# A change to a kernel

A Trainium2 kernel in raw Bass. Each change is traced through the code before it is run; then its result is given, and at the end why.

## The inputs

From the reference program:

~~~python
D_MODEL = 1024
BATCH = 1
SEQ = 256
DEPTH = 2
GRID_W = 64
CTX_LEN = 256
LN_EPS = 1e-5
D_CONV = 512
CONV_WIDTH = 31
N_Q_HEADS = 8
N_KV_HEADS = 2
HEAD_DIM = 64
WINDOW = 128
BLOCK = 128
ROPE_BASE = 10000.0
D_ATTN = N_Q_HEADS * HEAD_DIM
D_KV = N_KV_HEADS * HEAD_DIM
N_MLSTM_HEADS = 4
MLSTM_HEAD_DIM = 128
D_MLSTM = N_MLSTM_HEADS * MLSTM_HEAD_DIM
CHUNK = 64
N_GATE_COLS = 2 * 2 * N_MLSTM_HEADS
N_BRANCHES = 3
IN_SPLITS = (2 * D_CONV, D_ATTN, D_KV, D_KV, D_MLSTM, D_MLSTM, D_MLSTM, D_MLSTM, N_GATE_COLS, N_BRANCHES * D_MODEL)
D_IN = 2 * D_CONV + D_ATTN + 2 * D_KV + 4 * D_MLSTM + N_GATE_COLS + N_BRANCHES * D_MODEL
N_EXPERTS = 16
N_GROUPS = 4
EXPERTS_PER_GROUP = N_EXPERTS // N_GROUPS
TOP_K = 2
D_EXPERT = 512
kernel_name = "hybrid_conv_swa_mlstm_moe_dit"
_drawn_inputs = setup_inputs
def setup_inputs(seed: int = 0) -> dict:
    key = jax.random.key(seed)
    ks = iter(jax.random.split(key, 40))
    f32 = jnp.float32
    def nrm(shape, scale):
        return jax.random.normal(next(ks), shape, f32) * scale
    D = D_MODEL
    beta = (8.0 * DEPTH) ** -0.25
    f_bias = jnp.linspace(3.0, 6.0, N_MLSTM_HEADS, dtype=f32)
    ig_b = nrm((DEPTH, 2, N_MLSTM_HEADS), 0.1)
    fg_b = f_bias + nrm((DEPTH, 2, N_MLSTM_HEADS), 0.1)
    return {
        "x": nrm((BATCH, SEQ, D), 1.0),
        "c": nrm((BATCH, D), 1.0),
        "ctx": nrm((BATCH, CTX_LEN, D), 1.0),
        "c_ctx": nrm((D,), 1.0),
        "ln_in_g": 1.0 + nrm((D,), 0.02),
        "ln_in_b": nrm((D,), 0.02),
        "w_router": nrm((D, N_EXPERTS), D ** -0.5),
        "b_router": nrm((N_EXPERTS,), 0.01),
        "w_mod": nrm((DEPTH, D, 6 * D), D ** -0.5),
        "b_mod": nrm((DEPTH, 6 * D), 0.02),
        "w_in": nrm((DEPTH, D, D_IN), D ** -0.5),
        "conv_w": nrm((DEPTH, CONV_WIDTH, D_CONV), CONV_WIDTH ** -0.5),
        "conv_b": nrm((DEPTH, D_CONV), 0.02),
        "conv_ln_g": 1.0 + nrm((DEPTH, D_CONV), 0.02),
        "conv_ln_b": nrm((DEPTH, D_CONV), 0.02),
        "w_a_out": nrm((DEPTH, D_CONV, D), D_CONV ** -0.5),
        "attn_sink": nrm((DEPTH, N_Q_HEADS), 0.5),
        "w_b_out": nrm((DEPTH, D_ATTN, D), D_ATTN ** -0.5),
        "mlstm_gate_b": jnp.stack([ig_b, fg_b], axis=2),
        "mlstm_norm_g": 1.0 + nrm((DEPTH, D_MLSTM), 0.02),
        "w_c_out": nrm((DEPTH, D_MLSTM, D), D_MLSTM ** -0.5),
        "w_out": nrm((DEPTH, D, D), beta * D ** -0.5),
        "ln1_g": 1.0 + nrm((DEPTH, D), 0.02),
        "ln1_b": nrm((DEPTH, D), 0.02),
        "moe_w_gu": nrm((DEPTH, N_EXPERTS, D, 2 * D_EXPERT), D ** -0.5),
        "moe_w_dn": nrm((DEPTH, N_EXPERTS, D_EXPERT, D), beta * D_EXPERT ** -0.5),
        "ln2_g": 1.0 + nrm((DEPTH, D), 0.02),
        "ln2_b": nrm((DEPTH, D), 0.02),
    }
def setup_inputs(seed=0):
    import zlib
    import numpy as np
    out = dict(_drawn_inputs(seed))
    spreads = {}
    factors = {'conv_b': 6.042,
     'conv_ln_g': 7.382,
     'conv_ln_b': 8.0,
     'attn_sink': 22.82,
     'mlstm_norm_g': 7.351}
    for name, (base, spread) in spreads.items():
        noise = np.random.default_rng([zlib.crc32(name.encode()), seed]).standard_normal(out[name].shape)
        drawn = base * np.exp(spread * noise) if base else spread * noise
        out[name] = __import__('jax').numpy.asarray(drawn.astype(out[name].dtype))
    for name, factor in factors.items():
        out[name] = (out[name] * factor).astype(out[name].dtype)
    return out
~~~

## The kernel

This version passes the check below. Parts that the changes do not touch are left out, as marked.

~~~python
from contextlib import ExitStack
import numpy as np
import concourse.bass as bass
from concourse import mybir
F32 = mybir.dt.float32
ALU = mybir.AluOpType
ACT = mybir.ActivationFunctionType
AX_X = mybir.AxisListType.X
P = 128
D = 1024
KD = D // P
DEPTH = 2
S_LAT, S_CTX = 256, 256
T = S_LAT + S_CTX
TT = T // P
D_CONV, TAPS = 512, 31
PAD = TAPS // 2
CT = D_CONV // P
NQ, NKV, DH = 8, 2, 64
NH, MH = 4, 128
WINDOW, GRID_W, ROPE_BASE = 128, 64, 10000.0
# ... lines 22 to 24 left out
ALPHA = (2.0 * DEPTH) ** 0.25
A_SCALE = DH ** -0.5
K_SCALE = MH ** -0.5
NEG = -1e30
# ... lines 29 to 31 left out
ROTATED = 7
# ... lines 33 to 36 left out
MAX_BLOCKS = 48
NO_ROW = float(16 * T)
C_A, C_Q, C_K, C_V = 0, 1024, 1536, 1664
C_MQ, C_MK, C_MV, C_MO, C_MG, C_BG = 1792, 2304, 2816, 3328, 3840, 3856
SH1, SC1, G1, SH2, SC2, G2 = 0, 8, 16, 24, 32, 40
N_MOD = 6 * KD
# ... lines 43 to 50 stand in the diff
    [(0, u) for u in range(4)],
    [(0, u) for u in range(4, 12)],
# ... lines 53 to 60 left out
def mod_group(m, u):
    return next(g for g, group in enumerate(MOD_GROUPS) if (m, u) in group)
def halves_to(g):
    return sum(len(halves) for halves in MOD_HALVES[:g + 1])
# ... lines 65 to 74 stand in the diff
    lat, ctx = (0, 2 * P), None
    if s == 0:
# ... lines 77 to 94 left out
def blocks(layer):
    tokens = token_tiles(layer) * P
    return (TOP_K * tokens - NE) // CAP + NE
def block_quads(layer):
    return (blocks(layer) + QUAD - 1) // QUAD
NORM_TILES = [TT] + [token_tiles(l) for l in range(DEPTH) for which in range(2)]
def norm_halves(w):
    return sum(NORM_TILES[:w]) // 2
def on_scalar(which, h, k, tiles):
# ... lines 104 to 109 stand in the diff
    order += [("tr1", 0, 1, k) for k in range(2)] + [("modt", 0)]
    for l in range(DEPTH):
        nt = token_tiles(l)
        order += [("tr1", l, 0, k) for k in range(KD // 2) if l]
        order += [("tr1", l, 1, k) for k in range(2, KD // 2) if l == 0]
        for j in range(CT):
# ... lines 116 to 120 left out
        order += [("mqk", l, t) for t in range(8)]
        order += [("mv", l, c, h) for c in range(2) for h in range(TT // 2)]
# ... lines 123 to 137 stand in the diff
            order += [("bm", l, i)] if i < n else []
            order += [("hv", l, i - 2, t) for t in range(nt // 2)] if 0 <= i - 2 < n else []
            order += [("st", l, i - 1, s) for s in range(TT)] if 0 <= i - 1 < n else []
            order += [("modt", 2)] if l == 0 and i == COLUMNS_UNIT else []
# ... lines 142 to 153 left out
        order += [("nat", l, t, c) for t in range(nt // 2 - 1, nt) for c in range(2)]
        order += [("g2", l, c) for c in range(nt)]
# ... lines 156 to 162 stand in the diff
    place_in_block = np.broadcast_to(np.arange(P)[None, :] % CAP, (P, P))
    token = p + P * np.arange(TT)[None, :]
    block_row = np.broadcast_to(np.concatenate([np.arange(MAX_BLOCKS), CAP * np.arange(1, QUAD * TT)])[None, :],
# ... lines 166 to 168 left out
def host_constants():
    nf = DH // 4
# ... lines 171 to 182 left out
    band = np.where((np.abs(q - k) <= WINDOW) | (k >= S_LAT), 0.0, NEG).astype(np.float32).transpose(1, 0, 2)
# ... lines 184 to 195 left out
def build(nc, a, out):
    order, place = psum_order()
    with ExitStack() as ctx:
        def sb(name, shape):
            return ctx.enter_context(nc.sbuf_tensor(name, shape, F32))
        H = sb("H", [P, TT, D])
        uT = sb("uT", [P, KD, T])
        ring = sb("ring", [P, NS, SLOT])
        arena = sb("arena", [P, KD, T])
        upad = sb("upad", [P, CT, 2, S_LAT + 2 * PAD])
        convT = sb("convT", [P, CT, T])
        qkT = sb("qkT", [P, 6, T])
        v_tok = sb("v_tok", [P, TT, NKV * DH])
# ... lines 209 to 211 left out
        yab = sb("yab", [P, 8, T])
        wgate = sb("wgate", [P, KD, P])
        wrouter = sb("wrouter", [P, KD, 32])
        ident = sb("ident", [P, P])
        perm = sb("perm", [P, P])
        before = sb("before", [P, P])
        rope = sb("rope", [P, 2, S_LAT])
        band = sb("band", [P, 2, T])
# ... lines 220 to 229 left out
        sink = sb("sink", [P, DEPTH, NQ])
        norm_g = sb("norm_g", [P, DEPTH, NH * MH])
        b_router = sb("b_router", [P, NE])
        negM_tok = sb("negM_tok", [64, T])
# ... lines 234 to 236 left out
        ones_row = sb("ones_row", [64, T])
        ones_blk = sb("ones_blk", [P, NE])
        st = sb("st", [P, TT, 12])
# ... lines 240 to 250 stand in the diff
        r_cmp = gate_cols[:, 4, :].rearrange("p (t e) -> p t e", t=TT)
        r_hi = gate_cols[:, 5, :].rearrange("p (t g e) -> p t g e", t=TT, g=NG)
# ... lines 253 to 268 left out
        us = nc.dram_tensor("us", [T, D], F32).ap()
        ys = nc.dram_tensor("ys", [T * TOP_K * QUAD, D // QUAD], F32).ap()
        cw_rows = arena[0:TAPS, 0:DEPTH, :]
        small_rows = arena[0:N_MOD + 12, 2, 0:DEPTH * P].rearrange("r (l c) -> r l c", l=DEPTH)
        c_rows = arena[0:16, 3, 0:P]
        norm_rows = arena[0:32 * DEPTH, 4, 0:P]
# ... lines 275 to 281 stand in the diff
        y_tok = [buf.rearrange("p a b -> p (a b)")[:, u * 2 * D:(u + 1) * 2 * D] for buf in (arena[:, :, :], yab[:, :, :])
                 for u in range(2)]
# ... lines 284 to 317 left out
        hid_blk = qkT[:, 3, 0:2 * P].rearrange("p (u c) -> p u c", u=2)
        hT_blk = v_tok[:, 0:2, :]
        staging = [buf[:, 2 * x:2 * x + 2, :].rearrange("p a b -> p (a b)") for buf in (yab, uT, arena) for x in range(4)]
        ln_rows = mo_tok[:, :, :, :].rearrange("p a b c -> p (a b c)")
        ln_g, ln_b = ln_rows[:, 0:D], ln_rows[:, D:2 * D]
        g_rows = [qkT[:, 4:6, :].rearrange("p a b -> p (a b)"),
                  upad[:, :, :, :].rearrange("p a b c -> p (a b c)")[:, 0:D]]
        tri_buf = upad[:, :, :, :].rearrange("p a b c -> p (a b c)")[:, 0:2 * TT * P]\
# ... lines 326 to 331 stand in the diff
        yc = qkT
        sig = mqk
        psum = [ctx.enter_context(nc.psum_tensor(f"psum{b}", [P, 512], F32)) for b in range(BANKS)]
        def sem(name):
            return ctx.enter_context(nc.semaphore(name))
        ready = [sem(f"psum_ready{b}") for b in range(ROTATED)]
        drained = [sem(f"psum_drained{b}") for b in range(ROTATED)]
# ... lines 339 to 342 left out
        setup_loaded = sem("setup_loaded")
# ... lines 344 to 353 left out
        conv_ready, sq_ready, scaled_ready, ya_ready = (sem("conv_ready"), sem("conv_squares"), sem("conv_scaled"),
                                                        sem("ya_ready"))
# ... lines 356 to 362 stand in the diff
        merged_ready = sem("merged_ready")
        out_gates_ready = sem("output_gates_ready")
# ... lines 365 to 382 left out
        def bank(*key):
            return psum[place[key][0]]
        def wait_ready(eng, *key):
            eng.wait_ge(ready[place[key][0]], place[key][1] + 1)
        def wait_bank(pe, *key):
            if place[key][1] > 0:
                pe.wait_ge(drained[place[key][0]], place[key][1])
        def wait_drained(eng, *key):
            eng.wait_ge(drained[place[key][0]], place[key][1] + 1)
        def ready_of(*key):
            return ready[place[key][0]]
        def drained_of(*key):
            return drained[place[key][0]]
# ... lines 396 to 413 left out
        for l in range(DEPTH):
# ... lines 415 to 435 left out
                    used_modulation(mod_at(l, "mv", c, h))
            for c in range(2):
# ... lines 438 to 444 stand in the diff
            for j in range(KD // 2):
# ... lines 446 to 449 left out
                used(("yab", l, j), ("yb", l, last))
# ... lines 451 to 497 left out
        SETUP, SMALL, FIRST_SMALL = 16 * len(setup), 16 * len(small), 16 * len(first_small)
        @block.sync
        def _(sp):
            def load(key):
# ... lines 502 to 504 left out
                if kind == "mod":
                    u, half = key[2:]
                    w = slot_wide(s)
                    pairs = [(w[:, 2 * g:2 * g + 2, :],
                              wmod[l][:, 4 * half + 2 * g:4 * half + 2 * g + 2, u * 512:(u + 1) * 512])
                             for g in range(2)]
                elif kind == "a":
                    j = key[2]
                    pairs = [(w8[:, :, g * P:(g + 1) * P],
                              win[l][:, :, C_A + g * D_CONV + j * P:C_A + g * D_CONV + (j + 1) * P]) for g in range(2)]
                elif kind == "v":
                    pairs = [(w8[:, 4 * g:4 * g + 4, 0:P], win[l][:, 4 * g:4 * g + 4, C_V:C_V + P]) for g in range(2)]
                elif kind == "kk":
                    copies = [(w8[:, :, (2 * g + r) * DH:(2 * g + r + 1) * DH],
                               win[l][:, :, C_K + g * DH:C_K + (g + 1) * DH]) for r in range(2) for g in range(NKV)]
                    pairs = copies[0:2]
                    for dst, src in copies[2:4]:
                        sp.dma_start(dst, src).then_inc(k_copy_loaded, 16)
                elif kind in ("q", "mqk", "mv", "mo"):
                    c0 = {"q": C_Q, "mqk": C_MQ, "mv": C_MV, "mo": C_MO}[kind] + 256 * key[2]
                    pairs = [(w8[:, 4 * g:4 * g + 4, :], win[l][:, 4 * g:4 * g + 4, c0:c0 + 256]) for g in range(2)]
                elif kind in ("bga", "bgb", "bgc"):
                    c0 = C_BG + "abc".index(kind[2]) * D + 256 * key[2]
                    pairs = [(w8[:, 4 * g:4 * g + 4, :], win[l][:, 4 * g:4 * g + 4, c0:c0 + 256]) for g in range(2)]
                elif kind == "yab":
                    c = slice(256 * key[2], 256 * key[2] + 256)
                    pairs = [(w8[:, 4 * g:4 * g + 4, :], wbr[l][g][:, :, c]) for g in range(2)]
                elif kind == "yc":
                    c = slice(256 * key[2], 256 * key[2] + 256)
                    pairs = [(w8[:, 2 * g:2 * g + 2, :], wbr[l][2][:, 2 * g:2 * g + 2, c]) for g in range(2)]
                elif kind == "out":
                    c = slice(256 * key[2], 256 * key[2] + 256)
                    pairs = [(w8[:, 4 * g:4 * g + 4, :], wout[l][:, 4 * g:4 * g + 4, c]) for g in range(2)]
# ... lines 538 to 593 left out
        def _(pool):
# ... lines 595 to 652 left out
            for dst, src in setup:
                pool.dma_start(dst, src).then_inc(setup_loaded, 16)
# ... lines 655 to 669 left out
            for h in range(2):
                pool.wait_ge(x_loaded[h], 16)
# ... lines 672 to 678 stand in the diff
                return nc.tensor.matmul(dst, lhsT, rhs, start=start, stop=stop)
            def done(ins, *key):
                ins.then_inc(ready_of(*key), 1)
            pe.wait_ge(c_rows_loaded, FIRST_SMALL)
            done(nc.tensor.transpose(bank("c")[:, 0:16], c_rows, ident[0:16, 0:16]), "c")
# ... lines 684 to 697 left out
            for l in range(DEPTH):
# ... lines 699 to 715 left out
                def modulation_columns(g):
                    pe.wait_ge(mod_kept, g + 1)
                    wait_bank(pe, "modt", g)
# ... lines 719 to 773 left out
                pe.wait_ge(setup_loaded, SETUP)
# ... lines 775 to 807 left out
                def conv_norm(key, src):
                    wait_bank(pe, key, l)
                    for j in range(CT):
                        last = mm(bank(key, l)[:, 0:n], ones_mean[:, :], src[:, j, 0:n], j == 0, j == CT - 1)
                    done(last, key, l)
                by_token("mv", 0, TT)
                by_token("mv", 1, TT)
                pe.wait_ge(conv_ready, l + 1)
                conv_norm("mean", convT)
# ... lines 817 to 869 stand in the diff
                    src = grow[0:64, 5 if i < 4 else 6, (i % 4) * P:(i % 4 + 1) * P]
                    last = nc.tensor.transpose(bank("cols", l)[:, i * 64:(i + 1) * 64], src, ident[0:64, 0:64])
                done(last, "cols", l)
# ... lines 873 to 914 left out
                for h in range(NH):
                    wait_bank(pe, "yc", l, h)
                    for t in range(nt):
# ... lines 918 to 925 stand in the diff
                        branch_gates(j)
                    if j % 2 == 0:
                        wait_slot(pe, "yab", l, j // 2)
                        wait_slot(pe, "yc", l, j // 2)
                    wab, wc = slot8(slot_of("yab", l, j // 2)), slot8(slot_of("yc", l, j // 2))
                    for key, w, k0, y, y0 in (("ya", wab, 0, yab, 0), ("yb", wab, 4, yab, 4), ("yc_", wc, 0, yc, 0)):
# ... lines 932 to 939 left out
                def gate_rows(which, first):
                    for g in gate_groups(l):
                        wait_drained(pe, "modt", g)
# ... lines 943 to 1013 left out
                uses = {}
# ... lines 1015 to 1087 left out
        def _(act):
            chain = [0]
            def link(ins):
                chain[0] += 1
                ins.then_inc(act_chain, 1)
                act.wait_ge(act_chain, chain[0])
# ... lines 1094 to 1103 left out
            for l in range(DEPTH):
# ... lines 1105 to 1114 left out
                def modulate(which, h, k):
# ... lines 1116 to 1119 left out
                    for c in range(2):
                        x = 2 * k + c
                        last = f(uT[:, x, h * 256:(h + 1) * 256], bank(*key)[:, c * 256:(c + 1) * 256], ACT.Identity,
                                 bias=fold[:, 2 * l + which, 1, x, h:h + 1], scale=fold[:, 2 * l + which, 0, x, h:h + 1])
                    last.then_inc(drained_of(*key), 1)
                def norm_and_modulate(which):
# ... lines 1126 to 1130 left out
                    for h in range(tiles // 2):
# ... lines 1132 to 1135 left out
                        if which:
# ... lines 1137 to 1143 left out
                            f(router_rows[:, h * 256:(h + 1) * 256], bank("router", l, h)[:, 0:256], ACT.Copy)\
                                .then_inc(drained_of("router", l, h), 1)
                def natural(t):
                    for c in range(2):
                        wait_ready(act, "nat", l, t, c)
                        f(u_nat[:, t, :].rearrange("p (k r) -> p r k", k=KD)[:, c * 64:(c + 1) * 64, :],
                          bank("nat", l, t, c)[:, :].rearrange("p (r k) -> p r k", k=KD), ACT.Copy)\
                            .then_inc(drained_of("nat", l, t, c), 1)
                norm_and_modulate(0)
                for j in range(CT):
# ... lines 1154 to 1156 left out
                    f(arena[:, 4 + j % 2, 0:n], bank("gate", l, j)[:, 0:n], ACT.Sigmoid).then_inc(drained_of("gate", l, j), 1)
                wait_ready(act, "v", l)
                f(v_tok[:, :, :], bank("v", l)[:, :].rearrange("p (t d) -> p t d", t=TT), ACT.Copy)\
                    .then_inc(drained_of("v", l), 1)
                for t in (4, 5, 0, 1, 2, 3):
                    w = T if t >= 4 else n
                    wait_ready(act, "qk", l, t)
                    f(qkT[:, t, 0:w], bank("qk", l, t)[:, 0:w], ACT.Copy).then_inc(drained_of("qk", l, t), 1)
                for t in range(6):
                    wait_ready(act, "perm", l, t)
                    f(arena[:, t // 2, (t % 2) * S_LAT:(t % 2 + 1) * S_LAT], bank("perm", l, t)[:, 0:S_LAT], ACT.Copy)\
                        .then_inc(drained_of("perm", l, t), 1)
                for t in range(8):
                    w = n if t < 4 else T
                    wait_ready(act, "mqk", l, t)
                    f(mqk[:, t, 0:w], bank("mqk", l, t)[:, 0:w], ACT.Copy,
                      scale=1.0 if t < 4 else K_SCALE).then_inc(drained_of("mqk", l, t), 1)
                def values(c):
                    for h in range(TT // 2):
                        wait_ready(act, "mv", l, c, h)
                        key = ("mv", l, c, h)
                        f(mv_tok[:, 2 * h:2 * h + 2, 2 * c:2 * c + 2, 0:MH],
                          bank(*key)[:, :].rearrange("p (t g d) -> p t g d", t=2, g=2), ACT.Copy)\
                            .then_inc(drained_of(*key), 1)
                def output_gates(c):
                    for h in range(nt // 2):
                        key = ("mo", l, c, h)
                        wait_ready(act, *key)
                        f(mo_tok[:, 2 * h:2 * h + 2, 2 * c:2 * c + 2, :],
                          bank(*key)[:, :].rearrange("p (t g d) -> p t g d", t=2, g=2), ACT.Copy if c else ACT.Sigmoid)\
                            .then_inc(drained_of(*key), 1)
# ... lines 1188 to 1190 left out
                f(grow[0:64, 3, :], grow[0:64, 2, :], ACT.Ln, bias=1.0).then_inc(gate_l, 1)
                values(1)
                act.wait_ge(gate_m, l + 1)
                f(grow[0:64, 6, :], grow[0:64, 4, :], ACT.Exp, scale=-1.0).then_inc(gate_em, 1)
                wait_drained(act, "mean", l)
                f(sq[:, :, 0:n], convT[:, :, 0:n], ACT.Square).then_inc(sq_ready, 1)
# ... lines 1197 to 1199 left out
                f(yab[:, 0, 0:n], bank("var", l)[:, 0:n], ACT.Sqrt, bias=eps[:, :]).then_inc(drained_of("var", l), 1)
                act.wait_ge(scaled_ready, l + 1)
# ... lines 1202 to 1239 stand in the diff
                    act.wait_ge(tri_ready, len(UNITS) * l + i + 1)
                    if i >= 2:
                        wait_ready(act, "hv", l, i - 2, nt // 2 - 1)
                    for s in range(TT):
                        if s < nt:
                            last = f(w_buf[:, 4 * (i % 2) + s, s * P:(s + 1) * P], tri_buf[:, i % 2, s, :], ACT.Exp)
                        for t0, t1 in scan_ranges(s, d, n):
                            last = f(w_buf[:, 4 * (i % 2) + s, t0:t1], bank("bm", l, i)[:, t0:t1], ACT.Exp,
                                     bias=gate_cols[:, s, r:r + 1])
                    last.then_inc(drained_of("bm", l, i), 1)
# ... lines 1250 to 1256 left out
                for h in range(NH):
                    wait_ready(act, "yc", l, h)
                    f(yc[:, h, 0:n], bank("yc", l, h)[:, 0:n], ACT.Copy).then_inc(drained_of("yc", l, h), 1)
                for j in range(KD):
                    if j >= 2:
                        wait_drained(act, "yc_", l, j - 2)
                    for b, key in enumerate(("bga", "bgb", "bgc")):
                        wait_ready(act, key, l, j)
                        f(sig[:, 3 * (j % 2) + b, 0:n], bank(key, l, j)[:, 0:n], ACT.Sigmoid)\
                            .then_inc(drained_of(key, l, j), 1)
                def gate_rows(which):
                    for c in range(nt // 2 * 2):
                        key = ("g1" if which == 0 else "g2", l, c)
                        wait_ready(act, *key)
                        f(g_rows[c // 2][:, (c % 2) * 512:(c % 2 + 1) * 512], bank(*key)[:, :], ACT.Copy)\
                            .then_inc(drained_of(*key), 1)
# ... lines 1273 to 1275 left out
                f(r_sc[:, 0:nt, :], bank("scores", l)[:, 0:nt * NE].rearrange("p (t e) -> p t e", t=nt),
                  ACT.Sigmoid).then_inc(drained_of("scores", l), 1)
# ... lines 1278 to 1293 left out
                def hidden_copy(b):
# ... lines 1295 to 1297 left out
                    f(hT_blk[:, b % 2, :], psum[H_BANK[b % 2]][:, 0:P], ACT.Copy).then_inc(hidT_drained, 1)
                def silu(b):
# ... lines 1300 to 1303 left out
                    f(gated_blk[:, b % 2, :], psum[G_BANK[b % 2]][:, P:2 * P], ACT.Copy).then_inc(silu_ready, 1)
                def output(b):
# ... lines 1306 to 1309 left out
                    f(y_blk[:, u, :], psum[D_BANK[u]][:, 0:2 * P], ACT.Copy, scale=w_slot[:, b:b + 1]).then_inc(down_drained, 1)
# ... lines 1311 to 1332 left out
        def _(dve):
            v = nc.vector
            chain = [0]
            def link(ins):
                chain[0] += 1
                ins.then_inc(dve_chain, 1)
                dve.wait_ge(dve_chain, chain[0])
# ... lines 1340 to 1365 left out
            def gain_and_bias(w):
                l, which = divmod(w, 2)
                dve.wait_ge(ln_loaded, 32 * (w + 1))
                for t in range(NORM_TILES[w]):
# ... lines 1370 to 1373 left out
                    ins = v.scalar_tensor_tensor(H[:, t, :], ln_b, ALPHA, H[:, t, :], ALU.mult, ALU.add)
# ... lines 1375 to 1378 left out
            def fold_norm(w):
                l, which = divmod(w, 2)
                sh, sc = (SH1, SC1) if which == 0 else (SH2, SC2)
                scale, shift = modT[:, l, sc:sc + KD, :], modT[:, l, sh:sh + KD, :]
# ... lines 1383 to 1399 left out
            for l in range(DEPTH):
# ... lines 1401 to 1419 left out
                def modulate(which):
                    dve.wait_ge(folded, 2 * l + which + 1)
                    tiles = nt if which else TT
                    for h in range(tiles // 2):
                        for k in range(KD // 2):
# ... lines 1425 to 1433 left out
                            last.then_inc(drained_of(*key), 1)
# ... lines 1435 to 1437 left out
                for j in range(CT):
                    wait_ready(dve, "val", l, j)
                    wait_drained(dve, "gate", l, j)
                    v.tensor_tensor(upad[:, j, 0:streams, PAD:PAD + S_LAT],
                                    bank("val", l, j)[:, 0:n].rearrange("p (s t) -> p s t", s=streams),
                                    arena[:, 4 + j % 2, 0:n].rearrange("p (s t) -> p s t", s=streams), ALU.mult)\
                        .then_inc(drained_of("val", l, j), 1)
# ... lines 1445 to 1447 left out
                v.tensor_scalar(grow[:, 7, :], bank("ig", l)[:, :], gate_bias[:, l:l + 1], None, ALU.add)\
                    .then_inc(drained_of("ig", l), 1)
# ... lines 1450 to 1463 left out
                for t in range(6):
# ... lines 1465 to 1468 left out
                    v.tensor_tensor(qkT[:, t, 0:S_LAT], qkT[:, t, 0:S_LAT], partner, ALU.add).then_inc(rope_ready, 1)
# ... lines 1470 to 1500 left out
                v.tensor_tensor(convT[:, :, 0:n], convT[:, :, 0:n],
                                bank("mean", l)[:, 0:n].unsqueeze(1).broadcast_to([P, CT, n]), ALU.subtract)\
                    .then_inc(drained_of("mean", l), 1)
                wait_drained(dve, "var", l)
# ... lines 1505 to 1548 stand in the diff
                v.tensor_copy(gate_cols[:, :, :], bank("cols", l)[:, :].rearrange("p (i r) -> p i r", i=8))\
                    .then_inc(drained_of("cols", l), 1)
# ... lines 1551 to 1561 left out
                def weights(i):
                    h, d = UNITS[i]
                    wait_drained(dve, "bm", l, i)
                    for s in range(TT):
# ... lines 1566 to 1570 left out
                        last.then_inc(drained_of("st", l, i, s), 1)
                def outputs(i):
                    h, d = UNITS[i]
                    r = 32 * d + h
                    for half in range(nt // 2):
# ... lines 1576 to 1589 left out
                        last.then_inc(drained_of("hv", l, i, half), 1)
# ... lines 1591 to 1600 left out
                if l == 0:
                    for g in (1, 2):
                        wait_drained(dve, "modt", g)
# ... lines 1604 to 1612 left out
                v.tensor_reduce(hs[:, 1], hsq[:, 0:nt], AX_X, ALU.add).then_inc(hvar, 1)
# ... lines 1614 to 1618 left out
                wait_drained(dve, "mo", l, 0, nt // 2 - 1)
# ... lines 1620 to 1723 left out
                step = MAX_BLOCKS + 1
# ... lines 1725 to 1811 left out
~~~

## The check

Each version is built for the chip and then run in the instruction-level simulator with its race detector on. The run must end, and the outputs must be finite and agree with the reference within bounds. A version can fail by a data race, a semaphore race, a deadlock, NaN or inf, wrong values, a read of memory that it has not written, or a refusal by the build. The simulator fills memory that was never written with NaN and refuses most reads of bytes that still belong to an earlier tile.

## Change 1, to the kernel above

~~~diff
--- before.py
+++ after.py
@@ -43,8 +43,12 @@
 UNITS = [(h, d) for h in range(NH) for d in range(2)]
 def token_tiles(layer):
     return TT if layer < DEPTH - 1 else S_LAT // P
-def attention_units(layer):
-    return [(qt, h) for qt in range(token_tiles(layer)) for h in range(NQ)]
+def attention_groups(layer):
+    return [(qt, g) for qt in range(token_tiles(layer)) for g in range(NKV)]
+def attention_pairs(layer):
+    return [(qt, g, p) for qt, g in attention_groups(layer) for p in range(2)]
+def attention_steps(layer):
+    return len(attention_pairs(layer)) + 3
 def key_range(qt):
     return (0, T) if qt < S_LAT // P else (S_LAT, T)
 MOD_GROUPS = [
@@ -65,10 +69,10 @@
 def gate_groups(layer):
     return (1,) if layer == 0 else (2, 3)
 MOD_SPOTS = ([("mqk", t) for t in range(8)] + [("mv", c, h) for c in range(2) for h in range(2)]
-             + [("mo", h) for h in range(2)] + [("step", i) for i in (0, 2)] + [("step", i) for i in range(6, 32, 2)]
+             + [("mo", h) for h in range(2)] + [("step", i) for i in (0, 1)] + [("step", i) for i in range(4, 17)]
              + [("unit", i) for i in range(5)])
 MOD_SPREAD = dict(zip(MOD_SPOTS, MOD_HALVES[1] + MOD_HALVES[2]))
-COLUMNS_STEP, COLUMNS_UNIT = 6, 6
+COLUMNS_STEP, COLUMNS_UNIT = 4, 6
 def mod_at(layer, *spot):
     return MOD_SPREAD.get(spot) if layer == 0 else None
 def scan_ranges(s, d, n):
@@ -104,6 +108,16 @@
     if which:
         return k % 2 == 1 or (tiles > 2 and h == 0)
     return h == 0 or k == KD // 2 - 1
+def fixed_bank(key):
+    if key[0] == "S":
+        return 2 * (key[2] % 2) + key[3]
+    if key[0] == "PT":
+        return 4 + key[3]
+    if key[0] == "PV" or key == ("modt", 1):
+        return 6
+    if key[0] == "mo" and key[2] == 1:
+        return 4 + key[3]
+    return None
 def psum_order():
     order = [("c",), ("prep",)]
     order += [("tr1", 0, 0, k) for k in range(KD // 2)]
@@ -123,15 +137,14 @@
         order += [("mean", l)]
         order += [("mo", l, 0, h) for h in range(nt // 2)]
         order += [("var", l)]
-        order += [("S", l, 0), ("S", l, 1)]
+        order += [("S", l, i, u) for i in range(2) for u in range(2)]
         order += [("mo", l, 1, h) for h in range(nt // 2)]
-        n = len(attention_units(l))
-        for i in range(n + 3):
-            order += [("S", l, i)] if 2 <= i < n else []
-            order += [("PT", l, i - 2)] if 0 <= i - 2 < n else []
-            order += [("PV", l, i - 3)] if 0 <= i - 3 < n else []
+        n = len(attention_pairs(l))
+        for i in range(attention_steps(l)):
+            order += [("S", l, i, u) for u in range(2)] if 2 <= i < n else []
+            order += [("PT", l, i - 2, u) for u in range(2)] if 0 <= i - 2 < n else []
+            order += [("PV", l, i // 2 - 2)] if i % 2 == 0 and 0 <= i - 4 < n else []
             order += [("modt", 1)] if l == 0 and i == COLUMNS_STEP else []
-        order += [("yb_rows", l, t) for t in range(nt)]
         order += [("cols", l)]
         n = len(UNITS)
         for i in range(n + 2):
@@ -156,7 +169,14 @@
         order += [("count", l)]
         order += [("table", l)]
         order += [("modt", 3)] if l == 0 else []
-    return order, {key: (n % ROTATED, n // ROTATED) for n, key in enumerate(order)}
+    place, uses, turn = {}, [0] * ROTATED, 0
+    for key in order:
+        b = fixed_bank(key)
+        if b is None:
+            b, turn = turn % ROTATED, turn + 1
+        place[key] = (b, uses[b])
+        uses[b] += 1
+    return order, place
 def route_constants():
     p = np.arange(P)[:, None]
     blocks_from = np.broadcast_to(CAP * np.arange(MAX_BLOCKS + 1)[None, :], (P, MAX_BLOCKS + 1))
@@ -240,11 +260,12 @@
         mv = sb("mv", [P, TT, 2])
         sd = sb("sd", [P, TT])
         rstd = sb("rstd", [P, TT])
-        a_max = sb("a_max", [P, 3, 2])
-        a_sum = sb("a_sum", [P, 3, 4])
-        a_rden = sb("a_rden", [P, 4, 1])
+        neg_sink = sb("neg_sink", [P, DEPTH, NQ])
         den = sb("den", [P, 3, 2])
         hstat = sb("hstat", [P, 4, TT * NH])
+        per_head = hstat[:, :, :].rearrange("p a b -> p (a b)")
+        a_sum, a_ez, a_den, a_rden = (per_head[:, 8 * i:8 * i + 8].rearrange("p (b h) -> p b h", b=2) for i in range(4))
+        a_max, a_neg, a_z = (per_head[:, 32 + 8 * i:40 + 8 * i].rearrange("p (b u) -> p b u", b=4) for i in range(3))
         r_sc = sb("r_sc", [P, TT, NE])
         r_sel = sb("r_sel", [P, TT, NE])
         r_rank = sb("r_rank", [P, TT, NE])
@@ -275,7 +296,6 @@
         flat = arena[:, :, :].rearrange("p a b -> p (a b)")
         sq = flat[:, 0:CT * T].rearrange("p (a b) -> p a b", a=CT)
         grow = arena
-        s_buf = arena
         w_buf = arena
         merged = arena
         u_nat = flat.rearrange("p (a b) -> p a b", a=TT)
@@ -326,6 +346,10 @@
             .rearrange("p (u s t) -> p u s t", u=2, s=TT)
         r_cover = convT[0:1, 0:2, :].rearrange("p a b -> p (a b)")[:, 0:MAX_BLOCKS * NE].rearrange("p (b e) -> p b e", e=NE)
         mod_rows = upad[:, :, :, :].rearrange("p a b c -> p (a b c)")[:, 2 * TT * P:2 * TT * P + 512]
+        upad_flat = upad[:, :, :, :].rearrange("p a b c -> p (a b c)")
+        probs_buf = [[upad_flat[:, 0:T], upad_flat[:, T:2 * T]], [arena[:, 4, :], arena[:, 7, :]]]
+        rden_buf = upad_flat[:, 3 * T:3 * T + 2 * P]
+        pT_buf = [convT[:, :, :], arena[:, 0:4, :]]
         router_rows = upad[:, :, :, :].rearrange("p a b c -> p (a b c)")[:, 2 * TT * P:2 * TT * P + T]
         hacc = convT[:, :, :].rearrange("p t (h d) -> p t h d", h=NH)
         hsq = arena[:, 0:TT, :].rearrange("p t (h d) -> p t h d", h=NH)
@@ -356,7 +380,8 @@
         rope_ready = sem("rope_ready")
         yb_done = sem("attention_done")
         gate_x, gate_l, gate_m, gate_em = sem("gate_negabs"), sem("gate_softplus"), sem("gate_m"), sem("gate_exp_m")
-        s_ready, p_exp, p_ready = sem("scores_ready"), sem("probs_exp"), sem("probs_ready")
+        rden_kept = sem("reciprocal_rows_kept")
+        s_ready, p_exp, rden_ready = sem("scores_max_ready"), sem("probs_exp"), sem("reciprocals_ready")
         tri_ready = sem("tri_ready")
         hc_ready, hsq_ready, hvar, hstd, hn_ready = (sem("head_centered"), sem("head_squares"), sem("head_var"),
                                                      sem("head_std"), sem("head_normed"))
@@ -438,7 +463,7 @@
                 used(("mo", l, c), ("mo", l, c, nt // 2 - 1))
                 for h in range(2):
                     used_modulation(mod_at(l, "mo", h) if c == 0 else None)
-            for i in range(len(attention_units(l))):
+            for i in range(attention_steps(l)):
                 used_modulation(mod_at(l, "step", i))
             for i in range(len(UNITS)):
                 used_modulation(mod_at(l, "unit", i))
@@ -672,7 +697,8 @@
             pool.wait_ge(wgate_loaded, 64 * DEPTH)
             pool.wait_ge(setup_loaded, SETUP)
         u_base = lambda l, which: 4 * (2 * l + which)
-        n_att = [0, len(attention_units(0)), len(attention_units(0)) + len(attention_units(1))]
+        pairs_done = [0, len(attention_pairs(0))]
+        groups_done = [0, len(attention_groups(0))]
         @block.tensor
         def _(pe):
             def mm(dst, lhsT, rhs, start=True, stop=True):
@@ -817,53 +843,57 @@
                 by_token("mo", 0, nt)
                 pe.wait_ge(sq_ready, l + 1)
                 conv_norm("var", sq)
-                units = attention_units(l)
+                pairs, groups = attention_pairs(l), attention_groups(l)
                 pe.wait_ge(rope_ready, 6 * (l + 1))
                 def scores(i):
-                    qt, h = units[i]
+                    qt, g, p = pairs[i]
                     k0, k1 = key_range(qt)
-                    r = slice(DH * (h % 2), DH * (h % 2) + DH)
-                    wait_bank(pe, "S", l, i)
-                    done(mm(bank("S", l, i)[:, k0:k1], qkT[r, h // 2, qt * P:(qt + 1) * P],
-                            qkT[r, 4 + h // 4, k0:k1]), "S", l, i)
+                    for u in range(2):
+                        wait_bank(pe, "S", l, i, u)
+                    for u in range(2):
+                        r = slice(DH * u, DH * u + DH)
+                        done(mm(bank("S", l, i, u)[:, k0:k1], qkT[r, 2 * g + p, qt * P:(qt + 1) * P],
+                                qkT[r, 4 + g, k0:k1]), "S", l, i, u)
+                def outputs_of_group(x):
+                    qt, g = groups[x]
+                    k0, k1 = key_range(qt)
+                    for i in (2 * x, 2 * x + 1):
+                        for u in range(2):
+                            wait_drained(pe, "PT", l, i, u)
+                    pe.wait_ge(rden_ready, groups_done[l] + x + 1)
+                    wait_bank(pe, "PV", l, x)
+                    b = bank("PV", l, x)
+                    for p in range(2):
+                        for u in range(2):
+                            mm(b[u * DH:(u + 1) * DH, (2 + p) * P:(3 + p) * P],
+                               a_rden[:, x % 2, 2 * p + u:2 * p + u + 1].broadcast_to([P, DH]), ident[:, :])
+                    for kt in range(k0 // P, k1 // P):
+                        for u in range(2):
+                            last = mm(b[u * DH:(u + 1) * DH, 0:2 * P], v_tok[:, kt, g * DH:(g + 1) * DH],
+                                      pT_buf[x % 2][:, kt, u * 2 * P:(u + 1) * 2 * P], kt == k0 // P, kt == k1 // P - 1)
+                    done(last, "PV", l, x)
                 scores(0)
                 scores(1)
                 by_token("mo", 1, nt)
-                for i in range(len(units) + 3):
-                    if 2 <= i < len(units):
+                wait_drained(pe, "v", l)
+                for i in range(attention_steps(l)):
+                    if 2 <= i < len(pairs):
                         scores(i)
-                    if 0 <= i - 2 < len(units):
+                    if 0 <= i - 2 < len(pairs):
                         m = i - 2
-                        k0, k1 = key_range(units[m][0])
-                        pe.wait_ge(p_ready, n_att[l] + m + 1)
-                        wait_bank(pe, "PT", l, m)
-                        for kt in range(k0 // P, k1 // P):
-                            last = nc.tensor.transpose(bank("PT", l, m)[:, kt * P:(kt + 1) * P],
-                                                       s_buf[:, m % 3, kt * P:(kt + 1) * P], ident[:, :])
-                        done(last, "PT", l, m)
-                    if 0 <= i - 3 < len(units):
-                        m = i - 3
-                        qt, h = units[m]
-                        k0, k1 = key_range(qt)
-                        if m == 0:
-                            wait_drained(pe, "v", l)
-                        wait_drained(pe, "PT", l, m)
-                        wait_bank(pe, "PV", l, m)
-                        g = h // 4
-                        for kt in range(k0 // P, k1 // P):
-                            last = mm(bank("PV", l, m)[:, 0:DH], s_buf[:, 3 + m % 2, kt * P:(kt + 1) * P],
-                                      v_tok[:, kt, g * DH:(g + 1) * DH], kt == k0 // P, kt == k1 // P - 1)
-                        done(last, "PV", l, m)
+                        k0, k1 = key_range(pairs[m][0])
+                        pe.wait_ge(p_exp, pairs_done[l] + m + 1)
+                        for u in range(2):
+                            wait_bank(pe, "PT", l, m, u)
+                            for kt in range(k0 // P, k1 // P):
+                                last = nc.tensor.transpose(bank("PT", l, m, u)[:, kt * P:(kt + 1) * P],
+                                                           probs_buf[m % 2][u][:, kt * P:(kt + 1) * P], ident[:, :])
+                            done(last, "PT", l, m, u)
+                    if i % 2 == 0 and 0 <= i - 4 < len(pairs):
+                        outputs_of_group(i // 2 - 2)
                     modulation(mod_at(l, "step", i))
                     if l == 0 and i == COLUMNS_STEP:
                         modulation_columns(1)
-                for t in range(nt):
-                    wait_bank(pe, "yb_rows", l, t)
-                    wait_drained(pe, "PV", l, NQ * (t + 1) - 1)
-                    for c in range(4):
-                        last = nc.tensor.transpose(bank("yb_rows", l, t)[:, c * P:(c + 1) * P],
-                                                   convT[:, t, c * P:(c + 1) * P], ident[:, :])
-                    done(last, "yb_rows", l, t)
                 pe.wait_ge(gate_em, l + 1)
                 wait_bank(pe, "cols", l)
                 for i in range(8):
@@ -918,8 +948,7 @@
                         last = nc.tensor.transpose(bank("yc", l, h)[:, t * P:(t + 1) * P], hacc[:, t, h, :], ident[:, :])
                     done(last, "yc", l, h)
                 pe.wait_ge(ya_ready, CT * (l + 1))
-                for t in range(nt):
-                    wait_drained(pe, "yb_rows", l, t)
+                wait_drained(pe, "PV", l, len(groups) - 1)
                 for j in range(KD):
                     cols = (j % 2) * P
                     if j:
@@ -1202,38 +1231,43 @@
                 for j in range(CT):
                     f(yab[:, j, 0:n], convT[:, j, 0:n], ACT.Silu, bias=smallT[:, l, N_MOD + 8 + j:N_MOD + 9 + j],
                       scale=smallT[:, l, N_MOD + 4 + j:N_MOD + 5 + j]).then_inc(ya_ready, 1)
-                units = attention_units(l)
+                pairs = attention_pairs(l)
                 def probs(i):
-                    qt, h = units[i]
+                    qt, g, p = pairs[i]
                     k0, k1 = key_range(qt)
-                    act.wait_ge(s_ready, n_att[l] + i + 1)
-                    f(s_buf[:, i % 3, k0:k1], s_buf[:, i % 3, k0:k1], ACT.Exp, bias=a_max[:, i % 3, 1:2],
-                      accum_out=a_sum[:, i % 3, 0:1])
-                    f(a_sum[:, i % 3, 1:2], sink[:, l, h:h + 1], ACT.Exp, bias=a_max[:, i % 3, 1:2])\
-                        .then_inc(p_exp, 1)
+                    act.wait_ge(s_ready, pairs_done[l] + i + 1)
+                    for u in range(2):
+                        f(probs_buf[i % 2][u][:, k0:k1], bank("S", l, i, u)[:, k0:k1], ACT.Exp, scale=A_SCALE,
+                          bias=a_neg[:, i % 4, u:u + 1], accum_out=a_sum[:, (i // 2) % 2, 2 * p + u:2 * p + u + 1])\
+                            .then_inc(drained_of("S", l, i, u), 1)
+                    f(a_ez[:, (i // 2) % 2, 2 * p:2 * p + 2], a_z[:, i % 4, :], ACT.Exp).then_inc(p_exp, 1)
                 probs(0)
                 probs(1)
                 output_gates(1)
-                for i in range(len(units) + 2):
-                    if 0 <= i - 2 < len(units):
+                act.wait_ge(ya_ready, CT * (l + 1))
+                for i in range(len(pairs) + 4):
+                    if 0 <= i - 2 < len(pairs):
                         m = i - 2
-                        k0, k1 = key_range(units[m][0])
-                        wait_ready(act, "PT", l, m)
-                        if m >= 2:
-                            wait_ready(act, "PV", l, m - 2)
-                        f(s_buf[:, 3 + m % 2, k0:k1], bank("PT", l, m)[:, k0:k1], ACT.Copy)\
-                            .then_inc(drained_of("PT", l, m), 1)
-                    if 2 <= i < len(units):
+                        qt, g, p = pairs[m]
+                        k0, k1 = key_range(qt)
+                        if m >= 4 and m % 2 == 0:
+                            wait_ready(act, "PV", l, m // 2 - 2)
+                        for u in range(2):
+                            wait_ready(act, "PT", l, m, u)
+                            f(pT_buf[(m // 2) % 2][:, k0 // P:k1 // P, (2 * u + p) * P:(2 * u + p + 1) * P],
+                              bank("PT", l, m, u)[:, k0:k1].rearrange("p (k q) -> p k q", q=P), ACT.Copy)\
+                                .then_inc(drained_of("PT", l, m, u), 1)
+                    if 2 <= i < len(pairs):
                         probs(i)
                     if l == 0 and i == COLUMNS_STEP - 2:
                         keep_rows(1)
+                    if i % 2 and 0 <= i - 5 < len(pairs):
+                        x = i // 2 - 2
+                        wait_ready(act, "PV", l, x)
+                        f(rden_buf, bank("PV", l, x)[:, 2 * P:4 * P], ACT.Copy).then_inc(rden_kept, 1)
                 for h in range(nt // 2):
                     wait_drained(act, "mo", l, 1, h)
                 f(mo_tok[:, 0:nt, 2:4, :], mo_tok[:, 0:nt, 2:4, :], ACT.Sigmoid).then_inc(out_gates_ready, 1)
-                for t in range(nt):
-                    wait_ready(act, "yb_rows", l, t)
-                    f(yab[:, 4:8, t * P:(t + 1) * P], bank("yb_rows", l, t)[:, :].rearrange("p (c q) -> p c q", c=4),
-                      ACT.Copy).then_inc(drained_of("yb_rows", l, t), 1)
                 for i in range(len(UNITS)):
                     h, d = UNITS[i]
                     r = 32 * d + h
@@ -1505,44 +1539,43 @@
                 link(v.reciprocal(yab[:, 0, 0:n], yab[:, 0, 0:n]))
                 v.tensor_tensor(convT[:, :, 0:n], convT[:, :, 0:n],
                                 yab[:, 0:1, 0:n].broadcast_to([P, CT, n]), ALU.mult).then_inc(scaled_ready, 1)
-                units = attention_units(l)
-                def denominator(m):
-                    b = m % 3
-                    k0, k1 = key_range(units[m][0])
-                    dve.wait_ge(p_exp, n_att[l] + m + 1)
-                    link(v.tensor_tensor(a_sum[:, b, 2:3], a_sum[:, b, 0:1], a_sum[:, b, 1:2], ALU.add))
-                    v.reciprocal(a_rden[:, m % 4, :], a_sum[:, b, 2:3]).then_inc(p_ready, 1)
-                for i in range(len(units) + 3):
-                    if i == 2:
-                        denominator(1)
-                    if i < len(units):
-                        qt, h = units[i]
-                        k0, k1 = key_range(qt)
-                        b = i % 3
-                        wait_ready(dve, "S", l, i)
-                        if i >= 3:
-                            wait_ready(dve, "PT", l, i - 3)
+                pairs, groups = attention_pairs(l), attention_groups(l)
+                if l == 0:
+                    dve.wait_ge(setup_loaded, SETUP)
+                    link(v.tensor_scalar(neg_sink[:, :, :], sink[:, :, :], -1.0, None, ALU.mult))
+                def maxima(i):
+                    qt, g, p = pairs[i]
+                    k0, k1 = key_range(qt)
+                    b, h = i % 4, 4 * g + 2 * p
+                    for u in range(2):
+                        wait_ready(dve, "S", l, i, u)
+                        s = bank("S", l, i, u)
                         if k0 == 0:
-                            ins = v.scalar_tensor_tensor(s_buf[:, b, :], bank("S", l, i)[:, :], A_SCALE, band[:, qt, :],
-                                                         ALU.mult, ALU.add)
-                        else:
-                            ins = v.tensor_scalar(s_buf[:, b, k0:k1], bank("S", l, i)[:, k0:k1], A_SCALE, None, ALU.mult)
-                        ins.then_inc(drained_of("S", l, i), 1)
-                        wait_drained(dve, "S", l, i)
-                        link(v.tensor_reduce(a_max[:, b, 0:1], s_buf[:, b, k0:k1], AX_X, ALU.max))
-                        v.tensor_scalar(a_max[:, b, 1:2], a_max[:, b, 0:1], sink[:, l, h:h + 1], -1.0,
-                                        ALU.max, ALU.mult).then_inc(s_ready, 1)
-                    if 0 <= i - 1 < len(units) and i != 2:
-                        denominator(i - 1)
-                    if 0 <= i - 3 < len(units):
-                        m = i - 3
-                        qt, h = units[m]
-                        wait_ready(dve, "PV", l, m)
-                        dve.wait_ge(p_ready, n_att[l] + m + 1)
-                        if m == 0:
-                            dve.wait_ge(ya_ready, CT * (l + 1))
-                        v.tensor_scalar(convT[:, qt, h * DH:(h + 1) * DH], bank("PV", l, m)[:, 0:DH],
-                                        a_rden[:, m % 4, :], None, ALU.mult).then_inc(drained_of("PV", l, m), 1)
+                            far = slice((1 - qt) * P, (2 - qt) * P)
+                            link(v.tensor_tensor(s[:, far], s[:, far], band[:, qt, far], ALU.add))
+                        last = v.tensor_reduce(a_max[:, b, u:u + 1], s[:, k0:k1], AX_X, ALU.max)
+                    link(last)
+                    link(v.scalar_tensor_tensor(a_neg[:, b, :], a_max[:, b, :], -A_SCALE, neg_sink[:, l, h:h + 2],
+                                                ALU.mult, ALU.min))
+                    v.tensor_tensor(a_z[:, b, :], a_neg[:, b, :], sink[:, l, h:h + 2], ALU.add).then_inc(s_ready, 1)
+                def denominators(x):
+                    dve.wait_ge(p_exp, pairs_done[l] + 2 * x + 2)
+                    link(v.tensor_tensor(a_den[:, x % 2, :], a_sum[:, x % 2, :], a_ez[:, x % 2, :], ALU.add))
+                    v.reciprocal(a_rden[:, x % 2, :], a_den[:, x % 2, :]).then_inc(rden_ready, 1)
+                for i in range(len(pairs) + 4):
+                    if i < len(pairs):
+                        maxima(i)
+                    if i % 2 == 0 and 0 <= i - 2 < len(pairs):
+                        denominators(i // 2 - 1)
+                    if i % 2 and 0 <= i - 5 < len(pairs):
+                        x = i // 2 - 2
+                        qt, g = groups[x]
+                        dve.wait_ge(rden_kept, groups_done[l] + x + 1)
+                        b = bank("PV", l, x)
+                        v.tensor_tensor(yab[:, 4 + 2 * g:6 + 2 * g, qt * P:(qt + 1) * P],
+                                        b[:, 0:2 * P].rearrange("p (j q) -> p j q", j=2),
+                                        rden_buf.rearrange("p (j q) -> p j q", j=2), ALU.mult)\
+                            .then_inc(drained_of("PV", l, x), 1)
                     if l == 0 and i == COLUMNS_STEP + 1:
                         modulation(1)
                 wait_ready(dve, "cols", l)
~~~

### Trace

1. The diff, in order.
- `attention_units` gives way to groups, pairs and `attention_steps` = pairs + 3. Layer 0 has 8 groups, 16 pairs, 19 steps.
- `MOD_SPOTS` takes new steps, and `COLUMNS_STEP` goes from 6 to 4.
- `fixed_bank` puts S in banks 0-3, PT and the second `mo` in 4-5, PV and `("modt", 1)` in 6.
- `psum_order` gets new S/PT/PV keys, no `yb_rows`, and per-bank use counts.
- `a_*` columns move into `hstat`; `neg_sink` is new.
- `s_buf` is dropped; `probs_buf`, `rden_buf` and `pT_buf` are views of upad, arena and convT.
- Semaphores: `rden_kept` and `rden_ready` arrive, `p_ready` goes.
- Slot-use bookkeeping runs over `attention_steps`.
- PE: paired scores, per-group outputs and reciprocal rows, no `yb_rows` transposes.
- ACT: exp straight from PSUM, PT copies into a group layout, `rden_buf` copy.
- DVE: `maxima`, `denominators`, product into yab.

2. Sizes of the views. `per_head` has 4*16 = 64 columns. The four 8-wide views fill 0-31 and the three others fill 32-55, with no overlap. `upad_flat` has 4*2*286 = 2288 columns: probs take 0-1023, `mod_rows` 1024-1535, `rden_buf` 1536-1791. These are disjoint.

3. Is the mask still right? `far` for qt=0 is columns 128-255 and for qt=1 columns 0-127. Inside the tile's own block |q-k| is at most 127, below WINDOW, and k >= 256 is never masked. The 0 or -1e30 is added before scaling, which keeps its meaning. `a_neg` = min(-A_SCALE*max, -sink), the negated maximum, and `a_z` = sink minus that maximum. The exponentials agree with the old softmax. The add has one PSUM input and one SBUF input and writes fp32, which the Trainium skill's PSUM page allows VectorE.

4. Is the output layout right? Head 4g+2p+u is copied to columns (2u+p)*P of `pT_buf`. The PV matmul for u reads u*2P to (u+1)*2P and writes partitions 64u to 64u+63, columns p*P. The yab tile is 4+2g+p, so the feature is (2g+p)*128+64u+d = 64h+d, as wanted.

5. Do the shared PV bank's groups clear one another? The four reciprocal matmuls are single, with start and stop. The later kt=0 starts clear bits over bank 6, not data (the Trainium skill's PSUM page), so columns 256-511 survive. The u=0 and u=1 chains lie in quadrants 0-1 and 2-3, so neither `first_mm` disturbs the other's sum.

6. Is a small buffer reused too early? `denominators(x+2)` rewrites `a_rden[:, x%2]` at DVE trip 2x+6. For x=1 that is trip 8, after `maxima(8)` has waited for S(8), which PE issues after group 1's outputs at step 6. The TensorE page says matmuls complete in program order, so that holds. For the last, x=5, trip 16 has no `maxima`, but trip 15 waits `rden_kept` for group 5. `a_neg` slot i%4 is rewritten by `maxima(i+4)`, whose S needed ACT's drain of S(i+2). Both close.

7. Use counts of bank 6 in layer 0. In `psum_order`, trip i=4 appends `("PV", 0, 0)` because `i % 2 == 0 and 0 <= i - 4 < n`. The next line appends `("modt", 1)`, since COLUMNS_STEP is 4. Both map to bank 6. If PV 0 is use U, then modt 1 is use U+1.

8. PE around that point:
- Step 2: scores(2), PT(0).
- Step 3: scores(3), PT(1).
- Step 4: scores(4), PT(2), `outputs_of_group(0)`, modulation, `modulation_columns(1)`.
- Step 5: scores(5), PT(3).

Scores(4) needs S(2) drained by ACT's `probs(2)`, which runs at ACT trip 2. PV 0 needs PT(0), PT(1) and `rden_ready` 1, given by DVE trip 2. If the omitted waits are met, PE reaches `modulation_columns(1)`.

9. What does `modulation_columns(1)` need? Its printed lines are `pe.wait_ge(mod_kept, g + 1)` and `wait_bank(pe, "modt", g)`. The latter is `pe.wait_ge(drained[6], U+1)`. Uses 0 to U must all be drained, so PV 0 must be drained before PE can go on.

10. Who drains PV 0? Only the DVE product with `.then_inc(drained_of("PV", l, x), 1)`, under `if i % 2 and 0 <= i - 5 < len(pairs)`. The first such trip is i=5, giving x = 5//2-2 = 0. Could DVE reach it with PE parked in step 4? Trip 5 begins with `if i < len(pairs): maxima(i)`, and `maxima(5)` starts with `wait_ready(dve, "S", l, 5, 0)`. S(5) comes from `scores(5)`, which PE calls only at step 5. Scores 0 and 1 alone are issued ahead of the loop. The product lies below `maxima(5)` on the same in-order engine.

11. Could another path release it? The product also waits `rden_kept` 1, from ACT trip 5. ACT reaches that copy only after `wait_ready(act, "PT", l, 3, 0)`, issued by PE at step 5, and after `probs(5)`, which waits `s_ready` 6 from `maxima(5)`. ACT is therefore held twice by the same PE step. No other printed line increments bank 6's `drained` for this use.

The closed chain: PE step 4 waits for the drain of PV 0; the DVE product sits behind `maxima(5)`; `maxima(5)` waits for S(5); S(5) sits in PE step 5.

12. Would plain PV reuse stall too? PV 1 is issued in PE step 6, after scores(5) and PT(3) of step 5. DVE trip 5 and ACT trip 5 can then finish and drain PV 0. Only modt 1, placed between PV 0 and step 5, closes the cycle. Layer 1 has no modt there. The DVE drain of modt 1 itself, `modulation(1)` at trip 5, is also behind `maxima(5)`.

13. Remaining places. `probs_buf[1]` uses arena rows 4 and 7, where gate rows lived. ACT's read of grow row 4 comes before its own probs, but the last readers of row 7 are in left-out lines. `cols` reads rows 5 and 6, which the attention buffers do not touch. `pT_buf[0]` overwrites convT only after ACT waits `ya_ready`. The final `wait_drained(pe, "PV", l, len(groups) - 1)` covers yab 4-7 by DVE order. The broadcast `lhsT` is a step-0 free dimension with partitions still in dim 0; no printed rule forbids it.

14. Weighing. The wait cycle at layer 0, step 4 uses no data and no timing, so every schedule that reaches it stops there. The unseen gate-row readers are a weaker doubt, and the arithmetic and layouts hold. The forecast is that PE, DVE and ACT stop for ever during layer 0's attention, with PE on bank 6's drained count.

Verdict before the run: it deadlocks (chance of passing: 3 in 100).

### Result

The version deadlocked.

~~~text
DeadlockException: Deadlock detected!
simulate(): machine quiescent with 41 timeline(s) still parked — deadlock:
  core 0 I-11871: parked on SemWait { wait: SyncWait { sync_type: semaphore, id: 104, ant_name: Some("psum_ready4"), wait_mode: sem_ge_imm, wait_value: Some(12), wait_reg: None }, receive_overhead_ns: 8 }
  core 0 I-1235: parked on SemWait { wait: SyncWait { sync_type: semaphore, id: 157, ant_name: Some("head_normed"), wait_mode: sem_ge_imm, wait_value: Some(1), wait_reg: None }, receive_overhead_ns: 8 }
  core 0 I-13852: parked on SemWait { wait: SyncWait { sync_type: semaphore, id: 102, ant_name: Some("psum_ready2"), wait_mode: sem_ge_imm, wait_value: Some(10), wait_reg: None }, receive_overhead_ns: 7 }
[cut]
~~~

## Trying a fix

Steps 9 to 11 hold. `psum_ready2` at 10 is likely `maxima(5)`, since S(5,0) has bank 2; `psum_ready4` at 12 likely ACT's PT(3,0). `head_normed` is downstream; PE's line is cut. The columns must take bank 6 before PV 0: step 3.

~~~diff
--- before.py
+++ after.py
@@ -73,5 +73,5 @@
              + [("unit", i) for i in range(5)])
 MOD_SPREAD = dict(zip(MOD_SPOTS, MOD_HALVES[1] + MOD_HALVES[2]))
-COLUMNS_STEP, COLUMNS_UNIT = 4, 6
+COLUMNS_STEP, COLUMNS_UNIT = 3, 6
 def mod_at(layer, *spot):
     return MOD_SPREAD.get(spot) if layer == 0 else None
~~~

`psum_order` and PE both put modt 1 before PV 0. DVE drains it at trip 4, whose S(4) PE issues before PV 0, and `denominators(1)` needs only `probs(3)`. `keep_rows(1)` moves to ACT trip 1, after the last group 1 half at PE step 1, if the halves split as the spots suggest. The left-out bodies and the readers of arena row 7 and `tri_buf` are the remaining risk. Chance of passing: 77 in 100.

The patched version passed the check.

The run confirms the cycle is gone and the values agree; the patched version was not run on a chip. The patch cures the fault: `("modt", 1)` takes bank 6 before PV 0, and the pairing stays. "The columns must take bank 6 before PV 0" is too strong: by the printed waits, step 5 would serve too, after `scores(5)` and PT(3). The forecast on `keep_rows(1)` and the half split leans on left-out lines. PE now meets `mod_kept` one step earlier.

## Why change 1 failed

The rule comes from the code: a wait must not depend on work that stands behind it in its own in-order stream, even through other engines. Before the change, `n % ROTATED` gave `("modt", 1)` the bank used seven keys earlier, that of PV 1, which DVE drained in trip 4, two steps before. The hang guide in the Trainium skill lists unsatisfiable waits as a cause of kernel hangs, so a chip would hang too (not run).

The trace in hindsight. The forecast was right, and by the true cause. Steps 7 to 11 decided it, and they hold. The doubts of step 13, the last readers of gate row 7 and the broadcast `lhsT`, were left open there. The patched version has the same lines there and passed, which settles them for the checker only.

To carry over. When a change pins PSUM uses of different kinds to one bank in a software-pipelined loop, check for each use that the previous use's drain does not sit, on any engine, behind work that the waiting engine issues only after that wait.
